# A change to a kernel

A Trainium2 kernel in raw Bass. Each change is traced through the code before it is run; then its result is given, and at the end why.

## The inputs

From the reference program:

~~~python
D_MODEL = 1024
BATCH = 1
SEQ = 1024
DEPTH = 2
GRID_W = 64
CTX_LEN = 256
EPS = 1e-6
ATTN_QBLOCK = 128
ROPE_BASE = 10000.0
MLA_HEADS = 8
MLA_Q_RANK = 384
MLA_KV_RANK = 256
MLA_NOPE = 64
MLA_ROPE = 32
MLA_V = 64
ROPE_PAIRS = MLA_ROPE // 4
MLSTM_HEADS = 4
MLSTM_DH = 128
MLSTM_CONV = 3
MLSTM_CHUNK = 64
GLA_HEADS = 4
GLA_DK = 64
GLA_DV = 128
GLA_GATE_RANK = 16
GLA_TAU = 16.0
GLA_CHUNK = 64
NA_HEADS = 8
NA_DH = 64
NA_KH = 8
NA_KW = 16
BRANCH_A = MLA_HEADS * MLA_V
BRANCH_B = MLSTM_HEADS * MLSTM_DH
BRANCH_C = GLA_HEADS * GLA_DV
BRANCH_D = NA_HEADS * NA_DH
EVEN_SPLITS = (MLA_Q_RANK, MLA_KV_RANK, MLA_ROPE, BRANCH_B, BRANCH_B, BRANCH_B, BRANCH_B, 4 * MLSTM_HEADS, BRANCH_A + BRANCH_B)
ODD_SPLITS = (GLA_HEADS * GLA_DK, GLA_HEADS * GLA_DK, BRANCH_C, 2 * GLA_GATE_RANK, BRANCH_D, BRANCH_D, BRANCH_D, BRANCH_C + BRANCH_D)
EVEN_IN = sum(EVEN_SPLITS)
ODD_IN = sum(ODD_SPLITS)
DEPTH_2 = 1
N_MEM = 256
MEM_HEADS = 4
MEM_HEAD_DIM = 128
LRU_BLOCK = 64
def setup_inputs(seed=0):
    out = dict(first_inputs(seed))
    for name, value in second_inputs(seed + 1).items():
        if name != "x":
            out[name + "_2"] = value
    return out
def setup_inputs(seed=0):
    import zlib
    import numpy as np
    out = dict(_drawn_inputs(seed))
    spreads = {}
    factors = {'l0_norm': 5.104,
     'l0_b_mod': 2.871,
     'l0_mla_q_norm': 8.0,
     'l0_mla_w_uq': 4.925,
     'l0_mla_kv_norm': 8.0,
     'l0_mlstm_conv_b': 8.0,
     'l0_mlstm_b_i': 8.0,
     'l0_mlstm_norm': 6.343,
     'l1_norm': 3.585,
     'l1_b_mod': 3.457,
     'l1_gla_norm': 7.071,
     'l1_na_rpb': 8.0,
     'g_mix_2': 2.896,
     'b_gate_2': 23.756,
     'conv_b_2': 2.951,
     'b_rg_a_2': 57.2,
     'b_rg_x_2': 54.913,
     'rel_bias_2': 8.0,
     'g_mem_2': 8.0,
     'g_mlp_2': 4.398}
    for name, (base, spread) in spreads.items():
        noise = np.random.default_rng([zlib.crc32(name.encode()), seed]).standard_normal(out[name].shape)
        drawn = base * np.exp(spread * noise) if base else spread * noise
        out[name] = __import__('jax').numpy.asarray(drawn.astype(out[name].dtype))
    for name, factor in factors.items():
        out[name] = (out[name] * factor).astype(out[name].dtype)
    return out
~~~

## The kernel

This version passes the check below. Parts that the changes do not touch are left out, as marked.

~~~python
import math
from contextlib import ExitStack
import numpy as np
import concourse.bass as bass
from concourse import mybir
F32 = mybir.dt.float32
ALU = mybir.AluOpType
ACT = mybir.ActivationFunctionType
AX = mybir.AxisListType.X
P = 128
D = 1024
KD = D // P
NCTX, NLAT = 256, 1024
T = NCTX + NLAT
# ... lines 15 to 17 left out
WORDS = 51200
KV_WEIGHTS = 7680 + 5120 + 2560 + 1280 + 6400 + 3072
class Memory:
    whole, top = None, 0
# ... lines 22 to 24 left out
    Memory.spent, Memory.spent_by = Memory.sems, Memory.held
    Memory.sems, Memory.held = [], ExitStack()
# ... lines 27 to 31 left out
    Memory.spent, Memory.spent_by = [], None
class Stage:
# ... lines 34 to 40 left out
        Memory.top = self.bottom
        return self.stack.__exit__(*e)
    def sb(self, name, shape, dt=F32):
        words = 1
        for n in shape[1:]:
            words *= n
        a = Memory.whole[0:shape[0], Memory.top:Memory.top + words]
        Memory.top += -(-words // 8) * 8
        assert Memory.top <= WORDS, (self.name, name, Memory.top)
        dims = " ".join(f"d{n}" for n in range(len(shape) - 1))
        return a.rearrange(f"p ({dims}) -> p {dims}", **{f"d{n}": w for n, w in enumerate(shape[1:])})
    def ps(self, name, shape, dt=F32):
        return self.stack.enter_context(self.nc.psum_tensor(f"{self.name}_{name}", shape, dt))
    def sem(self, name):
        self.sems.append(Memory.held.enter_context(self.nc.semaphore(f"{self.name}_{name}")))
        Memory.sems.append(self.sems[-1])
        return self.sems[-1]
    def queue_sem(self, name):
        return Memory.kept.enter_context(self.nc.semaphore(f"{self.name}_{name}"))
    def go_to(self, at):
        assert Memory.top <= at, (Memory.top, at)
        Memory.top = at
# ... lines 63 to 66 left out
def column_sums(nc, bank, acc, ones, tiles):
    for t in tiles:
        last = nc.tensor.matmul(bank[:, t:t + 1], acc[:, t * P:(t + 1) * P], ones[:, 0:1], start=True, stop=True)
    return last
def spread(nc, bank, rcol, ident, tiles):
    for a, t in enumerate(tiles):
        last = nc.tensor.matmul(bank[:, a * P:(a + 1) * P], rcol[:, t:t + 1].broadcast_to([P, P]), ident[:], start=True, stop=True)
    return last
# ... lines 75 to 78 left out
def modulation(nc, name, io, mod, gain, H, rcol, ones, ident, eps):
    NC = NB = 4
    with Stage(nc, name) as s:
# ... lines 82 to 84 left out
        sq, total = s.sb("sq", [P, 2, T]), s.sb("total", [P, T])
# ... lines 86 to 88 left out
        acc = s.ps("acc", [P, 2, 512])
# ... lines 90 to 93 left out
        hsq, added, ssum, rooted = (s.sem(c) for c in ("hsq", "added", "ssum", "rooted"))
        in_sem, zeroed, silued = s.sem("in"), s.sem("zeroed"), s.sem("silued")
        w_ready = [s.sem(f"w_ready{i}") for i in range(NC)]
        mm_done, copied, turned = s.sem("mm_done"), s.sem("copied"), s.sem("turned")
# ... lines 98 to 149 left out
        def _(dve):
            nc.vector.memset(sc[:], 0.0).then_inc(zeroed, 1)
            def add(k):
                dve.wait_ge(hsq, k + 1)
                dve.drain()
                nc.vector.tensor_tensor(total[:], total[:], sq[:, k % 2, :], ALU.add).then_inc(added, 1)
            def copy(c):
                dve.wait_ge(mm_done, c + 1)
                if c >= 2:
                    dve.wait_ge(turned, c - 1)
                nc.vector.tensor_copy(part[:, c % 2, :], acc[:, c % 2, :]).then_inc(copied, 1)
# ... lines 161 to 170 left out
            nc.vector.reciprocal(rcol[:, 0:TT], rcol[:, 0:TT])
# ... lines 172 to 174 left out
            for v in range(2):
                nc.vector.tensor_tensor(mod[:, 0:2 * KD, v], col[:, :, v], b[:, 0:2 * KD], ALU.add)
# ... lines 177 to 183 stand in the diff
        steps += [("up", f + 1, j) for j in range(KD)]
        steps += [("down", f, j) for j in range(KD)]
    NS = len(steps)
    last_up = max(n for n, st in enumerate(steps) if st[0] == "up")
    ups = [sum(1 for st in steps[:n] if st[0] == "up") for n in range(NS + 1)]
    downs = [n - ups[n] for n in range(NS + 1)]
    ends = [(half, j) for half in range(2) for j in range(KD)]
# ... lines 191 to 221 stand in the diff
            for j in range(NS - last_up - NB, KD):
                sp.dma_start(x[:, j, :], io["w_mlp_out"][(3 * KD + j) * P:(3 * KD + j + 1) * P, :]).then_inc(end_ready[j], 16)
            for n, (half, k) in enumerate(ends):
                sp.wait_ge(fin, n + 1)
                sp.dma_start(io["out"][k * P:(k + 1) * P, half * 512:half * 512 + 512],
                             acc[:, k, half * 512:half * 512 + 512]).then_inc(out, 16)
# ... lines 228 to 255 stand in the diff
                    pe.wait_ge(end_ready[j], 16)
                if n < 6:
                    pe.wait_ge(added, downs[NS] - 3 + n // 2)
                else:
                    pe.wait_ge(end_add, n - 5)
                for k in range(KD):
                    if n == 0:
                        pe.wait_ge(squared, 3 * KD + k + 1)
                    last = nc.tensor.matmul(bank(n % 6), x[:, j, k * P:(k + 1) * P], hid[:, 1, k, half * 512:half * 512 + 512],
                                            start=k == 0, stop=k == KD - 1)
                last.then_inc(end_mm, 1)
            def sums_of(half):
                pe.wait_ge(sq_add, (KD - 1) * (half + 1))
                if half == 0:
                    pe.wait_ge(added, downs[NS])
# ... lines 271 to 273 left out
                last.then_inc(ssum, 1)
            def spread_out(half):
                pe.wait_ge(rinvd, half + 1)
                spread(nc, bank(6 + half), rcol, ident, range(4 * half, 4 * half + 4)).then_inc(spreaded, 1)
# ... lines 278 to 283 left out
                end_step(n)
            sums_of(1)
# ... lines 286 to 291 stand in the diff
                    if ups[n] >= 2:
                        act.wait_ge(squared, ups[n] - 1)
                    nc.scalar.activation(ev[:, ups[n] % 2, :], prod[:, n % NB, :], ACT.Relu).then_inc(relued, 1)
            def root(half):
                act.wait_ge(ssum, half + 1)
                nc.scalar.activation(rcol[:, 4 * half:4 * half + 4], bank(7)[:, 0:4], ACT.Sqrt, bias=eps, scale=1.0 / D).then_inc(rooted, 1)
            for n, (half, j) in enumerate(ends):
                act.wait_ge(end_add, n + 1)
                if n == 0:
                    nc.scalar.activation(ev[:, 0, 0:1], eps, ACT.Sqrt)
# ... lines 302 to 304 left out
                nc.scalar.activation(sq[:, j % 2, :] if j else total[:, o:o + 512], acc[:, j, o:o + 512], ACT.Square).then_inc(sqd, 1)
                if n == 9:
                    root(0)
# ... lines 308 to 319 stand in the diff
                    nc.vector.tensor_tensor(hid[:, f % 2, j, :], ev[:, ups[n] % 2, :], ev[:, ups[n] % 2, :],
                                            ALU.mult).then_inc(squared, 1)
                else:
                    dve.wait_ge(mm_done, n + 1)
                    nc.vector.tensor_tensor(acc[:, j, :], prod[:, n % NB, :], acc[:, j, :], ALU.add).then_inc(added, 1)
            def add_square(n):
                half, j = ends[n]
                o = half * 512
                if j:
                    dve.wait_ge(sqd, n + 1)
                    dve.drain()
                    nc.vector.tensor_tensor(total[:, o:o + 512], total[:, o:o + 512], sq[:, j % 2, :], ALU.add).then_inc(sq_add, 1)
            def inverse(half):
                dve.wait_ge(rooted, half + 1)
# ... lines 334 to 340 stand in the diff
            for n, (half, j) in enumerate(ends):
                dve.wait_ge(end_mm, n + 1)
                to = acc[:, j, half * 512:half * 512 + 512]
                nc.vector.tensor_tensor(to, bank(n % 6), to, ALU.add).then_inc(end_add, 1)
                if n:
                    add_square(n - 1)
# ... lines 347 to 350 left out
            add_square(15)
# ... lines 352 to 356 left out
def gemm_tm(nc, name, x, kt, t0, tn, w_dram, n, out_dram):
    with Stage(nc, name) as s:
        w = s.sb("w", [P, kt, n])
        ev = s.sb("ev", [P, 2, n])
        cols = chunks(0, n)
        prod = s.ps("prod", [P, 2, len(cols) * 512])
# ... lines 363 to 391 left out
    def __init__(self, q, keys, vt, out, bias=None):
        self.q, self.keys, self.vt, self.out, self.bias = q, keys, vt, out, bias
# ... lines 394 to 414 left out
def mla_block(nc, name, U, H, io, v_dram, a_dram, n_dram, f_dram, o_dram, mod, gain, rcol, mod1, ones, ident, eps, ahead):
    TILES, CH, evc = mla_stream()
    NT, NCH, NW, NE = len(TILES), len(CH), 7, 2
# ... lines 418 to 440 left out
    scale = 96 ** -0.5
    with Stage(nc, name) as s:
# ... lines 443 to 447 left out
        RING, K, V = 0, 7680, 7680 + 5120
        QS = V + 2560
        LAT = QS + 1280
# ... lines 451 to 456 left out
        lat = part(LAT, 5, T)
        uqw, ukw, uvw = part(WM, 8, 384), part(WM + 3072, 4, 256), part(WM + 4096, 4, 256)
        tab = part(WM + 5120, T)
        sq, rinv = part(K, 2, T), part(K + 2560, T)
        t1, ev = part(V, T), part(V + T, NE, 512)
# ... lines 462 to 467 left out
        banks = s.ps("banks", [P, 8, 512])
# ... lines 469 to 471 left out
        w_ready = [s.sem(f"w_ready{i}") for i in range(NW)]
# ... lines 473 to 475 left out
        misc_in, g_in, g_out, wm_in = (s.queue_sem(c) for c in ("misc_in", "g_in", "g_out", "wm_in"))
        biased, logged, g_max, floored = (s.sem(c) for c in ("biased", "logged", "g_max", "floored"))
        squared, summed, rooted, scaled, roped, kr_mm = (s.sem(c) for c in ("squared", "summed", "rooted", "scaled", "roped", "kr_mm"))
        spreaded, lifted, normed = s.sem("spreaded"), s.sem("lifted"), s.sem("normed")
# ... lines 480 to 486 left out
            def load_w(t):
                if t >= NW:
                    sp.wait_ge(chunked, end_of[t - NW])
                what, j = TILES[t]
                if what == "mod":
                    src = io["l1_w_mod"][j * P:(j + 1) * P, :] if j < 24 else io["l0_w_gate"][(j - 24) * P:(j - 23) * P, :]
                else:
                    src = io["l0_w_in"][l0_row(what, j):l0_row(what, j) + P, :]
                sp.dma_start(w[:, t % NW, :], src).then_inc(w_ready[t % NW], 16)
# ... lines 496 to 974 left out
def mlstm_block(nc, name, U, H, io, v_dram, a_dram, n_dram, f_dram, o_dram, mod, mod1, gain, rcol, ones, ident, eps, ahead, ahead_at):
    DH = 128
    scale = DH ** -0.5
    TILES, CH, fill = mlstm_stream()
    NT, NCH, NW, NO = len(TILES), len(CH), 4, 8
# ... lines 980 to 987 left out
    with Stage(nc, name) as s:
# ... lines 989 to 1001 left out
        EA, EX = s.sb("EA", [P, 3, 2, TT]), s.sb("EX", [P, 2, 3, 2, TT])
# ... lines 1003 to 1008 left out
        total, osq = flat[:, 0:T], flat[:, T:T + 1024].rearrange("p (a t) -> p a t", a=2)
# ... lines 1010 to 1012 left out
        banks = s.ps("banks", [P, 8, 512])
        w_ready = [s.sem(f"w_ready{i}") for i in range(NW)]
# ... lines 1015 to 1020 left out
        sgd, hmd, sqd, ssd, rooted, normed = (s.sem(c) for c in ("sgd", "hmd", "sqd", "ssd", "rooted", "normed"))
        h_in, osqd, added, ssum, rootc = (s.sem(c) for c in ("h_in", "osqd", "added", "ssum", "rootc"))
# ... lines 1023 to 1027 left out
            def load_w(t):
                if t >= NW:
                    if t - NW < NT:
                        sp.wait_ge(chunked, end_of[t - NW])
                    else:
                        sp.wait_ge(omm, 3 * (t - NW - NT + 1))
                if t < NT:
                    r = l0_row(*TILES[t])
                    src = io["l0_w_in"][r:r + P, :]
                else:
                    src = io["l0_w_out"][(t - NT) * P:(t - NT + 1) * P, :]
                sp.dma_start(w[:, t % NW, :], src).then_inc(w_ready[t % NW], 16)
# ... lines 1040 to 1453 left out
            def add_square(n):
                o, wd = T3[n % 3]
                dve.wait_ge(osqd, n + 1)
                nc.vector.tensor_tensor(total[:, o:o + wd], total[:, o:o + wd], osq[:, n % 2, 0:wd], ALU.add).then_inc(added, 1)
# ... lines 1458 to 1485 left out
def gla_layer(nc, name, U, H, io, nq_dram, nk_dram, nv_dram, z_dram, osum, mod1, gain, rcol, ident):
# ... lines 1487 to 1489 left out
    NT = CH[-1][0] + 1
    NA = end_of[8]
    NW, NP, NE = 3, 4, 2
# ... lines 1493 to 1498 left out
    lat = [n >= 2 for _, n, _ in slots]
    early, NB = range(NA, NA + 2), NA + 2
# ... lines 1501 to 1503 left out
    with Stage(nc, name) as s:
# ... lines 1505 to 1520 left out
        ev = s.sb("ev", [P, NE, 512])
# ... lines 1522 to 1524 left out
        prod = s.ps("prod", [P, NP, 512])
        const_in, zeroed = s.sem("const_in"), s.sem("zeroed")
        w_ready = [s.sem(f"w_ready{i}") for i in range(NW)]
        chunked, evicted = s.sem("chunked"), s.sem("evicted")
        stored = [s.sem(f"stored{i}") for i in range(NE)]
        spreaded, lifted, normed = s.sem("spreaded"), s.sem("lifted"), s.sem("normed")
# ... lines 1531 to 1548 left out
        def load_w(sp, j):
            if j >= NW:
                sp.wait_ge(chunked, end_of[j - NW])
            sp.dma_start(w[:, j % NW, :], io["l1_w_in"][j * P:(j + 1) * P, :]).then_inc(w_ready[j % NW], 16)
# ... lines 1553 to 1610 left out
        def _(pe):
# ... lines 1612 to 1632 left out
            def outputs(i):
                ch, n, c = slots[i]
                hp, d = chains[ch]
                OU = GL[:, 2 + i % 2, :]
# ... lines 1637 to 1721 left out
        def _(dve):
# ... lines 1723 to 1796 left out
            def state(i):
                ch, n, c = slots[i]
                hp, d = chains[ch]
                OU = GL[:, 2 + i % 2, :]
# ... lines 1801 to 1808 left out
                for h in range(2):
                    r = slice(64 * h, 64 * h + 64)
                    up = OU[r, 256 + h * P:256 + (h + 1) * P]
# ... lines 1812 to 1865 left out
def l2_stream():
    proj = lambda g: [(what, 2 * g + j) for what in ("dq", "dk", "dv") for j in range(2)]
    gates = [("bg", n) for n in range(24)]
# ... lines 1869 to 1881 left out
    for f in fills:
        a, b = first[at], end[at + len(f) - 1]
# ... lines 1884 to 1890 stand in the diff
    chunk_end = {t: end_of[n] for t, n in tile_at.items()}
    NT, NCH = len(TILES), len(CH)
    NW, NE = 4, 3
# ... lines 1894 to 1900 left out
    scale = 64 ** -0.5
    mscale = P ** -0.5
    SUMUP = (50, 54)
    with Stage(nc, name) as s:
        w = s.sb("w", [P, NW, D])
        ev = s.sb("ev", [P, NE, 512])
        yl = s.sb("yl", [P, 6, NLAT])
# ... lines 1908 to 1914 stand in the diff
            n = math.prod(dims)
            names = " ".join(f"d{i}" for i in range(len(dims)))
            return area[:, o:o + n].rearrange(f"p ({names}) -> p {names}", **{f"d{i}": d for i, d in enumerate(dims)})
        ODD, EVEN, BIAS, LATE = 0, 6144, 12288, 12288 + 2560
        qb, kb = [part(b, 2, NLAT) for b in (EVEN, ODD)], [part(b + 2048, 2, NLAT) for b in (EVEN, ODD)]
        vb = [part(b + 4096, 8, 256) for b in (EVEN, ODD)]
        qm = part(ODD, 4, NLAT)
        bias, bias2 = part(BIAS, 8, 256), part(BIAS + 2048, 4, P)
        sco, pr = part(LATE, 2, 2, 256), part(LATE + 512 * 2, 2, 2, 256)
        gt, xc, r, ig, av, tn = (part(ODD + NLAT * i, NLAT) for i in range(6))
        x, g1 = part(LATE, 1032), part(LATE + 1032, NLAT)
# ... lines 1926 to 1933 left out
        oT = part(EVEN, 4, NLAT)
        ob = part(EVEN + 4096, 4, 12, 66)
        cw, cs, ctot = (part(EVEN + 4096 + 3168 + o, 4, n) for o, n in ((0, 12), (48, 12), (96, 4)))
# ... lines 1937 to 1943 stand in the diff
        chunked, evicted = s.sem("chunked"), s.sem("evicted")
        stored = [s.sem(f"stored{i}") for i in range(NE)]
        const_in, tabled, tab_copied, filled = (s.sem(c) for c in ("const_in", "tabled", "tab_copied", "filled"))
        gn_in, spreaded, unormed = (s.sem(c) for c in ("gn_in", "spreaded", "unormed"))
        lam_exp, lam_done = s.sem("lam_exp"), s.sem("lam_done")
        conved, squared, polyed, rg, sig, gsig, expd, doubled, rooted, lru_done = (
            s.sem(c) for c in ("conved", "squared", "polyed", "rg", "sig", "gsig", "expd", "doubled", "rooted", "lru_done"))
        scored, maxed, exped, normed, trans, copied, pv, oev = (
# ... lines 1952 to 1958 stand in the diff
        y_tr, y_copied, gate_sig, yprod, merged, oprod, oadd = (
            s.sem(c) for c in ("y_tr", "y_copied", "gate_sig", "yprod", "merged", "oprod", "oadd"))
# ... lines 1961 to 1968 left out
        def _(sp):
            def load_w(t):
                if NW <= t:
# ... lines 1972 to 1981 stand in the diff
                    row = {"x": 0, "gt": 6, "dq": 12, "dk": 18, "qm": 24, "bg": 28}
                    if what in row:
                        src = io["w_in"][(row[what] + j) * P:(row[what] + j + 1) * P, :]
                    else:
                        src = io[{"dv": "w_in_v", "mk": "w_mem_k", "mv": "w_mem_v"}[what]][j * P:(j + 1) * P, :]
                elif t < NT + 16:
                    j, half = divmod(t - NT, 2)
                    dst, src = w[:, t % NW, 0:768], io["w_y"][j * P:(j + 1) * P, half * 768:half * 768 + 768]
                else:
                    j = t - NT - 16
                    src = io["w_out"][j * P:(j + 1) * P, :]
                sp.dma_start(dst, src).then_inc(w_ready[t % NW], 16)
            def store(n):
                e, j, o = ev_of[n], CH[n][2], CH[n][3]
                sp.wait_ge(evicted, n + 1)
                sp.dma_start(gates_dram[j * P:(j + 1) * P, o:o + 512], ev[:, e % NE, :]).then_inc(stored[e % NE], 16)
# ... lines 1998 to 2003 stand in the diff
            sp.dma_start(H[:, 0:3, 0:256], io["w_rg_a"].rearrange("p (a c) -> p a c", a=3)).then_inc(const_in, 16)
            sp.dma_start(H[:, 3:6, 0:256], io["w_rg_x"].rearrange("p (a c) -> p a c", a=3)).then_inc(const_in, 16)
            sp.dma_start(bgate[:], io["b_gate"]).then_inc(const_in, 16)
            load_w(2)
            for n in range(NCH):
                t = CH[n][0]
                if n == first_of[t]:
                    load_w(t + NW - 1)
# ... lines 2012 to 2017 left out
            gv = gates_dram.rearrange("(b j p) t -> j p b t", b=3, p=P)
            for j in range(2):
# ... lines 2020 to 2033 stand in the diff
            pool.dma_start(hot, io["rel_hot"]).then_inc(hot_in, 16)
            pool.wait_ge(tab_copied, 3)
            pool.dma_start(dt_dram, res).then_inc(dt_out, 16)
            pool.wait_ge(dt_out, 16)
            for h in range(12):
                pool.dma_start(rep_dram[h:h + 1, :].rearrange("a (q y) -> (a q) y", y=384),
                               dt_dram[h:h + 1, h // 4 * 384:h // 4 * 384 + 384].broadcast_to([P, 384])).then_inc(rep_out, 16)
            pool.wait_ge(rep_out, 16 * 12)
            pool.wait_ge(filled, 1)
            for g in range(2):
                for h in range(4):
                    src = bass.AP(rep_dram.tensor, (4 * g + h) * P * 384 + 127, [[383, P], [1, 256]])
                    pool.dma_start(bias[:, 4 * g + h, :], src).then_inc(bias_in, 16)
# ... lines 2047 to 2050 left out
            for i in range(48):
# ... lines 2052 to 2055 left out
                if g == 0:
                    pool.dma_start(od_dram[u * P:(u + 1) * P, cols], src).then_inc(od_out[i % 4], 16)
# ... lines 2058 to 2073 left out
        def _(pe):
            def chunk(n):
# ... lines 2076 to 2083 left out
                for a in range({"dv": 2, "mv": 2}.get(what, 1)):
                    for k in range(KD):
                        wk = w[:, t % NW, k * P:(k + 1) * P]
                        if what == "dv":
# ... lines 2088 to 2091 left out
                            lat = U[:, k, NCTX:T]
# ... lines 2093 to 2229 left out
            def branch_products(n):
# ... lines 2231 to 2233 left out
                if half == 0:
                    for tt in (t, t + 1):
                        pe.wait_ge(w_ready[tt % NW], 16 * (tt // NW + 1))
                if n == 0:
                    pe.wait_ge(evicted, NCH)
                if n >= 2:
                    pe.wait_ge(merged, n - 1)
                wl, wo = w[:, t % NW, :], w[:, (t + 1) % NW, :]
                bk = 3 * (n % 2)
                for k in range(6):
                    nc.tensor.matmul(banks[:, bk, :], wl[:, k * P:(k + 1) * P], yl[:, k, o:o + 512], start=k == 0, stop=k == 5)
# ... lines 2245 to 2249 left out
                    last = nc.tensor.matmul(banks[:, bk + 1, :], wo[:, 512 + k * P:512 + (k + 1) * P], ydT[:, k, o:o + 512],
                                            start=k == 0, stop=k == 1)
# ... lines 2252 to 2278 stand in the diff
                t, what, j, o = CH[n]
                act.wait_ge(chunked, n + 1)
                src = prod[:, n % 2, :]
# ... lines 2282 to 2285 left out
                elif what == "gt":
# ... lines 2287 to 2321 left out
            def recurrence(i):
# ... lines 2323 to 2325 left out
                nc.scalar.activation(ig, banks[:, 4:6, :].rearrange("p a t -> p (a t)"), ACT.Sigmoid,
                                     bias=par[:, i, 6:7]).then_inc(sig, 1)
# ... lines 2328 to 2344 left out
            def soft(i):
# ... lines 2346 to 2350 left out
                for hh in range(2):
                    if g < 3:
                        last = nc.scalar.activation(pr[:, i % 2, hh, 0:nk], sco[:, i % 2, hh, 0:nk], ACT.Exp,
                                                    bias=osb[:, i % 4, hh, 64:65], scale=1.0, accum_out=osb[:, i % 4, hh, 65:66])
                    else:
                        last = nc.scalar.activation(pr[:, i % 2, hh, :], S[:, i % 2, hh * 256:hh * 256 + 256], ACT.Exp,
                                                    bias=nm[:, i % 2, hh:hh + 1], scale=mscale, accum_out=sums[:, i % 2, hh:hh + 1])
# ... lines 2358 to 2361 left out
            nc.scalar.activation(lam[:, 1, :], lam[:, 1, :], ACT.Exp, scale=-1.0).then_inc(lam_exp, 1)
# ... lines 2363 to 2384 left out
            for j in range(KD):
                act.wait_ge(g_in[j % 2], 16 * (j // 2 + 1))
                for b in range(3):
                    last = nc.scalar.activation(gy[:, j % 2, b, :], gy[:, j % 2, b, :], ACT.Sigmoid,
                                                bias=bgate[:, b * KD + j:b * KD + j + 1])
# ... lines 2390 to 2406 stand in the diff
                l0, e, z, z2, acc = (lam[:, n, :] for n in range(5))
                dve.wait_ge(const_in, 16 * 5)
# ... lines 2409 to 2411 left out
                nc.vector.reciprocal(z, z)
# ... lines 2413 to 2416 left out
                nc.vector.memset(acc, 1.0 / 19)
# ... lines 2418 to 2432 left out
            def table_copy(c):
                o, n = ((0, 512), (512, 512), (1024, 128))[c]
                dve.wait_ge(tabled, c + 1)
                nc.vector.tensor_scalar(res[:, o:o + n], O[0:12, c % 2, 0:n], 8.0, None, ALU.mult).then_inc(tab_copied, 1)
# ... lines 2437 to 2465 left out
            def highest(i):
# ... lines 2467 to 2481 left out
                for hh in range(2):
                    b = bias2[:, 2 * j + hh, :] if g == 2 else bias[:, 4 * g + 2 * j + hh, 256 - nk:256]
                    nc.vector.tensor_tensor_reduce(
                        out=sco[:, i % 2, hh, 0:nk], in0=S[:, hh, 0:nk], in1=b,
                        scale=scale, scalar=-3.0e38, op0=ALU.add, op1=ALU.max, accum_out=mx[:, i % 2, hh:hh + 1])
# ... lines 2487 to 2519 left out
            def combine_rest(c):
# ... lines 2521 to 2534 left out
                nc.vector.reciprocal(ctot, ctot[:])
                dve.drain()
                for t in range(4):
# ... lines 2538 to 2544 stand in the diff
                dve.wait_ge(spreaded, half + 1)
                cols = slice(NCTX + 512 * half, NCTX + 512 * half + 512)
                for kk in range(KD):
                    nc.vector.scalar_tensor_tensor(out=U[:, kk, cols], in0=H[:, kk, cols], scalar=gn[:, 2, kk:kk + 1],
# ... lines 2549 to 2569 left out
            for m in range(4):
                f, half = divmod(m, 2)
                dve.wait_ge(y_tr, m + 1)
                nc.vector.tensor_copy(ydT[:, f, half * 512:half * 512 + 512], O[:, m % 2, :]).then_inc(y_copied, 1)
            for n in range(16):
                j, half = divmod(n, 2)
                o, bk = half * 512, 3 * (n % 2)
                dve.wait_ge(yprod, n + 1)
# ... lines 2578 to 2581 left out
                dve.drain()
                nc.vector.tensor_tensor(g[0], g[0], g[1], ALU.add)
# ... lines 2584 to 2611 stand in the diff
    ws = min(max(r - 4, 0), 8)
    return ws - s0, ws - r + 7
def na_block(nc, name, U, H, io, nq_dram, nk_dram, nv_dram, z_dram, osum, mod1, rcol, ones, ident, eps):
# ... lines 2615 to 2618 left out
    keys = [NCTX + n for n in wide]
# ... lines 2620 to 2628 left out
    NO, NW, GATE0 = 8, 3, 8
    with Stage(nc, name) as s:
# ... lines 2631 to 2634 left out
        gl, gf, gm = s.sb("gl", [P, 4]), s.sb("gf", [P, KD]), s.sb("gm", [P, KD])
# ... lines 2636 to 2650 left out
        total = flat[:, 0:2048].rearrange("p (a t) -> p a t", a=2)
        sq = early[:, 0:2048].rearrange("p (a i t) -> p a i t", a=2, i=2)
        msq = early[:, 3584:3584 + 2048].rearrange("p (k t) -> p k t", k=KD)
        lhs = s.sb("lhs", [97, P])
        banks = s.ps("banks", [P, 8, 512])
# ... lines 2656 to 2659 left out
        w_ready = [s.sem(f"w_ready{i}") for i in range(NW)]
        osqd, osum1, grooted, ginv, zsil, ygla = (
            s.sem(c) for c in ("osqd", "osum1", "grooted", "ginv", "zsil", "ygla"))
# ... lines 2663 to 2666 left out
        omm, oadd, sqd, added, ssum, rooted, msqd, msum, mrooted, minv, mspread = (
# ... lines 2668 to 2675 left out
        def _(sp):
# ... lines 2677 to 2680 left out
            def load_w(j):
                if j >= NW:
                    sp.wait_ge(omm, 2 * (j - NW + 1))
                sp.dma_start(w[:, j % NW, :], io["l1_w_out"][j * P:(j + 1) * P, :]).then_inc(w_ready[j % NW], 16)
# ... lines 2685 to 3051 left out
def lower_layers(nc, io, scratch, H, U, rcol, ones, ident, eps):
    with Stage(nc, "lower") as s:
# ... lines 3054 to 3056 left out
        ahead, ahead_at = [s.sem(f"ahead{i}") for i in range(2)], Memory.top + KV_WEIGHTS
# ... lines 3058 to 3060 left out
        with Stage(nc, "odd") as s1:
# ... lines 3062 to 3065 left out
            na_block(nc, "na", U, H, io, nqd, nkd, nvd, zd, osum[:], mod1, rcol, ones, ident, eps[:])
def program(nc, io, stop=None):
    def scratch(name, shape):
        return nc.dram_tensor(f"scratch_{name}", list(shape), F32, kind="Internal").ap()
    Memory.held, Memory.kept, Memory.sems, Memory.top = ExitStack(), ExitStack(), [], 0
    with Memory.kept, nc.sbuf_tensor("sbuf", [P, WORDS], F32) as whole, \
            Stage(nc, "keep") as s:
        Memory.whole = whole
        H = s.sb("H", [P, KD, T])
        U = s.sb("U", [P, KD, T])
        ones, ident, eps = s.sb("ones", [P, P]), s.sb("ident", [P, P]), s.sb("eps", [P, 1])
# ... lines 3077 to 3086 stand in the diff
def tile_fm(w, mult=2):
    K, M = w.shape
# ... lines 3089 to 3202 left out
    io = {n[3:]: nc.dram_tensor(n, list(v.shape), mybir.dt.from_np(v.dtype), kind="ExternalInput").ap()
          for n, v in arrays.items()}
# ... lines 3205 to 3208 left out
~~~

## The check

Each version is built for the chip and then run in the instruction-level simulator with its race detector on. The run must end, and the outputs must be finite and agree with the reference within bounds. A version can fail by a data race, a semaphore race, a deadlock, NaN or inf, wrong values, a read of memory that it has not written, or a refusal by the build. The simulator fills memory that was never written with NaN and refuses most reads of bytes that still belong to an earlier tile.

## Change 1, to the kernel above

~~~diff
--- before.py
+++ after.py
@@ -177,7 +177,7 @@
             dve.drain()
             for v in range(2):
                 nc.vector.scalar_tensor_tensor(out=gain[:, :, v], in0=mod[:, KD:2 * KD, v], scalar=1.0, in1=g[:], op0=ALU.add, op1=ALU.mult)
-def mlp_block(nc, name, U, H, io, rcol, ones, ident, eps):
+def mlp_block(nc, name, U, H, io, rcol, ones, ident, eps, ahead, ahead_at, last_squares, banks):
     NB = 4
     steps = [("up", 0, j) for j in range(KD)]
     for f in range(3):
@@ -191,31 +191,34 @@
     x = U[:, :, NCTX:T]
     acc = H[:, :, NCTX:T]
     with Stage(nc, name) as s:
+        s.go_to(ahead_at)
         w = s.sb("w", [P, NB, KD * P])
-        ev = s.sb("ev", [P, 2, NLAT])
+        ev, total = s.sb("ev", [P, 2, NLAT]), s.sb("total", [P, NLAT])
         hid = s.sb("hid", [P, 2, KD, NLAT])
-        total, sq = s.sb("total", [P, NLAT]), s.sb("sq", [P, 2, 512])
-        g, gf = s.sb("g", [P, KD]), s.sb("gf", [P, KD])
-        prod = s.ps("prod", [P, NB, NLAT])
+        sq = s.sb("sq", [P, 2, 512])
+        gf = s.sb("gf", [P, KD])
+        prod = banks[:].rearrange("p (a b) t -> p a (b t)", b=2)
         bank = lambda n: prod[:, n // 2, (n % 2) * 512:(n % 2) * 512 + 512]
         w_ready = [s.sem(f"w_ready{b}") for b in range(NB)]
         end_ready = [s.sem(f"end_ready{j}") for j in range(KD)]
-        g_in, spreaded, normed = s.sem("g_in"), s.sem("spreaded"), s.sem("normed")
+        g_in, g, spreaded, normed = s.sem("g_in"), s.sb("g", [P, KD]), s.sem("spreaded"), s.sem("normed")
+        tail_add, tail_sq, tail_sum, tail_ssum, tail_root, tail_inv = (
+            s.sem(c) for c in ("tail_add", "tail_sq", "tail_sum", "tail_ssum", "tail_root", "tail_inv"))
         mm_done, relued, squared, added = (s.sem(c) for c in ("mm_done", "relued", "squared", "added"))
         end_mm, end_add, sqd, sq_add, ssum, rooted, rinvd, fin, out = (
             s.sem(c) for c in ("end_mm", "end_add", "sqd", "sq_add", "ssum", "rooted", "rinvd", "fin", "out"))
         block = s.block()
         @block.sync
         def _(sp):
+            sp.dma_start(g[:], io["g_mlp"]).then_inc(g_in, 16)
+            sp.dma_start(gf[:], io["g_final"]).then_inc(g_in, 16)
             for n, (kind, f, j) in enumerate(steps):
-                if n >= NB:
-                    sp.wait_ge(mm_done, n - NB + 1)
+                if n < NB:
+                    continue
+                sp.wait_ge(mm_done, n - NB + 1)
                 rows = slice((f * KD + j) * P, (f * KD + j + 1) * P)
                 src = io["w_mlp_in"][rows, :] if kind == "up" else io["w_mlp_out"][rows, :]
                 sp.dma_start(w[:, n % NB, :], src).then_inc(w_ready[n % NB], 16)
-                if n == 0:
-                    sp.dma_start(g[:], io["g_mlp"]).then_inc(g_in, 16)
-                    sp.dma_start(gf[:], io["g_final"]).then_inc(g_in, 16)
                 if n >= last_up + NB:
                     j = n - last_up - NB
                     sp.dma_start(x[:, j, :], io["w_mlp_out"][(3 * KD + j) * P:(3 * KD + j + 1) * P, :]).then_inc(end_ready[j], 16)
@@ -228,28 +231,45 @@
             sp.wait_ge(out, 16 * 2 * KD)
         @block.tensor
         def _(pe):
-            for half in range(2):
-                spread(nc, bank(6 + half), rcol, ident, range(4 * half, 4 * half + 4)).then_inc(spreaded, 1)
+            def products(n, half):
+                kind, f, j = steps[n]
+                o = half * 512
+                for k in range(KD):
+                    if kind == "up":
+                        if n == 0 and half:
+                            pe.wait_ge(normed, k + 1)
+                        rhs = x[:, k, o:o + 512]
+                    else:
+                        if j == 0 and half == 0:
+                            pe.wait_ge(squared, f * KD + k + 1)
+                        rhs = hid[:, f % 2, k, o:o + 512]
+                    last = nc.tensor.matmul(prod[:, n % NB, o:o + 512], w[:, n % NB, k * P:(k + 1) * P], rhs,
+                                            start=k == 0, stop=k == KD - 1)
+                if half:
+                    last.then_inc(mm_done, 1)
+            pe.wait_ge(ahead[0], 16)
+            products(0, 0)
+            pe.wait_ge(tail_sum, 1)
+            column_sums(nc, bank(6)[:, 0:8], last_squares, ones, range(4)).then_inc(tail_ssum, 1)
+            pe.wait_ge(ahead[1], 16)
+            products(1, 0)
+            pe.wait_ge(tail_inv, 1)
+            spread(nc, bank(7), rcol, ident, range(4, 8)).then_inc(spreaded, 1)
+            products(0, 1)
+            products(1, 1)
             for n, (kind, f, j) in enumerate(steps):
-                pe.wait_ge(w_ready[n % NB], 16 * (n // NB + 1))
-                if n >= NB:
+                if n < 2:
+                    continue
+                if n < NB:
+                    pe.wait_ge(ahead[n], 16)
+                else:
+                    pe.wait_ge(w_ready[n % NB], 16 * (n // NB))
                     if steps[n - NB][0] == "up":
                         pe.wait_ge(relued, ups[n - NB + 1])
                     else:
                         pe.wait_ge(added, downs[n - NB + 1])
-                for o in (0, 512):
-                    for k in range(KD):
-                        if kind == "up":
-                            if n == 0:
-                                pe.wait_ge(normed, o // 512 * KD + k + 1)
-                            rhs = x[:, k, o:o + 512]
-                        else:
-                            if j == 0 and o == 0:
-                                pe.wait_ge(squared, f * KD + k + 1)
-                            rhs = hid[:, f % 2, k, o:o + 512]
-                        last = nc.tensor.matmul(prod[:, n % NB, o:o + 512], w[:, n % NB, k * P:(k + 1) * P], rhs,
-                                                start=k == 0, stop=k == KD - 1)
-                last.then_inc(mm_done, 1)
+                for half in range(2):
+                    products(n, half)
             def end_step(n):
                 half, j = ends[n]
                 if half == 0:
@@ -286,6 +306,10 @@
             spread_out(1)
         @block.scalar
         def _(act):
+            act.wait_ge(tail_add, 1)
+            nc.scalar.activation(sq[:, 0, :], acc[:, KD - 1, 512:1024], ACT.Square).then_inc(tail_sq, 1)
+            act.wait_ge(tail_ssum, 1)
+            nc.scalar.activation(rcol[:, 4:8], bank(6)[:, 0:4], ACT.Sqrt, bias=eps, scale=1.0 / D).then_inc(tail_root, 1)
             for n, (kind, f, j) in enumerate(steps):
                 if kind == "up":
                     act.wait_ge(mm_done, n + 1)
@@ -308,12 +332,16 @@
             root(1)
         @block.vector
         def _(dve):
+            nc.vector.tensor_tensor(acc[:, KD - 1, 512:1024], bank(7), acc[:, KD - 1, 512:1024], ALU.add).then_inc(tail_add, 1)
+            dve.wait_ge(tail_sq, 1)
+            nc.vector.tensor_tensor(last_squares, last_squares, sq[:, 0, :], ALU.add).then_inc(tail_sum, 1)
+            dve.wait_ge(tail_root, 1)
+            nc.vector.reciprocal(rcol[:, 4:8], rcol[:, 4:8]).then_inc(tail_inv, 1)
             dve.wait_ge(g_in, 32)
-            for half in range(2):
-                dve.wait_ge(spreaded, half + 1)
-                for k in range(KD):
-                    nc.vector.scalar_tensor_tensor(out=x[:, k, half * 512:half * 512 + 512], in0=acc[:, k, half * 512:half * 512 + 512],
-                                                   scalar=g[:, k:k + 1], in1=bank(6 + half), op0=ALU.mult, op1=ALU.mult).then_inc(normed, 1)
+            dve.wait_ge(spreaded, 1)
+            for k in range(KD):
+                nc.vector.scalar_tensor_tensor(out=x[:, k, 512:1024], in0=acc[:, k, 512:1024],
+                                               scalar=g[:, k:k + 1], in1=bank(7), op0=ALU.mult, op1=ALU.mult).then_inc(normed, 1)
             for n, (kind, f, j) in enumerate(steps):
                 if kind == "up":
                     dve.wait_ge(relued, ups[n] + 1)
@@ -334,7 +362,7 @@
                 nc.vector.reciprocal(rcol[:, 4 * half:4 * half + 4], rcol[:, 4 * half:4 * half + 4]).then_inc(rinvd, 1)
             def finish(half, k):
                 if k == 0:
-                    dve.wait_ge(spreaded, 3 + half)
+                    dve.wait_ge(spreaded, 2 + half)
                 to = acc[:, k, half * 512:half * 512 + 512]
                 nc.vector.scalar_tensor_tensor(out=to, in0=to, scalar=gf[:, k:k + 1], in1=bank(6 + half), op0=ALU.mult,
                                                op1=ALU.mult).then_inc(fin, 1)
@@ -1884,7 +1912,7 @@
         fill += [range(a + k * (b - a) // 16, a + (k + 1) * (b - a) // 16) for k in range(16)]
         at += len(f)
     return tiles, CH, first, end, fill
-def latent_block(nc, name, U, H, io, gates_dram, od_dram, dt_dram, rep_dram, rcol, ones, ident, eps):
+def latent_block(nc, name, U, H, io, gates_dram, od_dram, dt_dram, rep_dram, rcol, ones, ident, eps, ahead, banks):
     TILES, CH, first_of, end_of, fill = l2_stream()
     units = l2_units()
     tile_at = {t: n for n, t in enumerate(TILES)}
@@ -1908,7 +1936,7 @@
         area = s.sb("area", [P, 12288 + 2560 + 2056])
         par, spc, lam = s.sb("par", [P, 6, 8]), s.sb("spc", [P, 3, 6]), s.sb("lam", [P, 6, 6])
         bgate = s.sb("bgate", [P, 24])
-        gn = s.sb("gn", [P, 3, KD])
+        gn = s.sb("gn", [P, 4, KD])
         small = s.sb("small", [P, 4, 2, 2])
         mx, nm, sums, rinv = (small[:, i] for i in range(4))
         def part(o, *dims):
@@ -1937,7 +1965,6 @@
         dm = U[:, :, 0:256]
         ydT = part(EVEN + 4096, 2, NLAT)
         gy = part(ODD, 2, 3, NLAT)
-        banks = s.ps("banks", [P, 8, 512])
         r1 = banks[:, 0:2, :]
         prod, S, TR, O = banks[:, 0:2], banks[:, 2:4], banks[:, 4:6], banks[:, 6:8]
         w_ready = [s.sem(f"w_ready{i}") for i in range(NW)]
@@ -1952,7 +1979,9 @@
             s.sem(c) for c in ("scored", "maxed", "exped", "normed", "trans", "copied", "pv", "oev"))
         hot_in, dt_out, rep_out, bias_in, o_in = (s.queue_sem(c) for c in ("hot_in", "dt_out", "rep_out", "bias_in", "o_in"))
         total = prT[:].rearrange("p a t -> p (a t)")
-        osqd, added, ssum, rootc = (s.sem(c) for c in ("osqd", "added", "ssum", "rootc"))
+        osqd, added, ssum, rootc, rinvd = (s.sem(c) for c in ("osqd", "added", "ssum", "rootc", "rinvd"))
+        late_in = [s.sem(f"late_in{j}") for j in range(4)]
+        w_out = [w[:, (NT + 16 + j) % NW, :] if j < 4 else yl[:, j - 4, :] for j in range(KD)]
         od_out = [s.queue_sem(f"od_out{i}") for i in range(4)]
         low_sem, cexp, combined = s.sem("low"), s.sem("cexp"), s.sem("combined")
         g_in = [s.sem(f"g_in{i}") for i in range(2)]
@@ -1972,10 +2001,8 @@
                     before = t - NW
                     if before < NT:
                         sp.wait_ge(chunked, end_of[before])
-                    elif before < NT + 16:
+                    else:
                         sp.wait_ge(yprod, 2 * ((before - NT) // 2 + 1))
-                    else:
-                        sp.wait_ge(oprod, 2 * (before - NT - 16 + 1))
                 dst = w[:, t % NW, :]
                 if t < NT:
                     what, j = TILES[t]
@@ -1998,6 +2025,7 @@
             load_w(0)
             sp.dma_start(gn[:, 0, :], io["final_norm"]).then_inc(gn_in, 16)
             sp.dma_start(gn[:, 1, :], io["g_mix"]).then_inc(gn_in, 16)
+            sp.dma_start(gn[:, 3, :], io["g_mlp"]).then_inc(gn_in, 16)
             sp.dma_start(par[:], io["lru_par"].rearrange("(i p) c -> p i c", p=P)).then_inc(const_in, 16)
             sp.dma_start(lam[:, 0, :], io["lam"]).then_inc(const_in, 16)
             load_w(1)
@@ -2020,14 +2048,19 @@
                 sp.dma_start(gy[:, j], gv[j]).then_inc(g_in[j], 16)
             for j in range(KD):
                 for t in (NT + 2 * j, NT + 2 * j + 1):
-                    if t + NW - 1 < NT + 24:
+                    if t + NW - 1 < NT + 20:
                         load_w(t + NW - 1)
                 if j + 2 < KD:
                     sp.wait_ge(merged, 2 * (j + 1))
                     sp.dma_start(gy[:, j % 2], gv[j + 2]).then_inc(g_in[j % 2], 16)
-            for t in range(NT + 16, NT + 24):
-                if t + NW - 1 < NT + 24:
-                    load_w(t + NW - 1)
+            load_w(NT + 19)
+            sp.wait_ge(yprod, 16)
+            for j in range(4, KD):
+                sp.dma_start(w_out[j], io["w_out"][j * P:(j + 1) * P, :]).then_inc(late_in[j - 4], 16)
+            for j in range(4):
+                sp.wait_ge(oprod, KD + j + 1)
+                n = (NT + 16 + j) % NW
+                sp.dma_start(w_out[j], io["w_mlp_in"][n * P:(n + 1) * P, :]).then_inc(ahead[n], 16)
         @block.gpsimd
         def _(pool):
             pool.dma_start(lhs, io["rel_bias"]).then_inc(hot_in, 16)
@@ -2252,27 +2285,37 @@
                 last.then_inc(yprod, 1)
             for n in range(16):
                 branch_products(n)
+            def half_norm_sums():
+                pe.wait_ge(added, KD - 1)
+                column_sums(nc, banks[:, 2], total, ones, range(4)).then_inc(ssum, 1)
+            def half_norm_spread():
+                pe.wait_ge(rinvd, 1)
+                spread(nc, banks[:, 3], rcol, ident, range(4)).then_inc(spreaded, 1)
             for n in range(16):
-                j, half = divmod(n, 2)
+                half, j = divmod(n, KD)
                 t = NT + 16 + j
-                if half == 0:
+                if half == 0 and j < 4:
                     pe.wait_ge(w_ready[t % NW], 16 * (t // NW + 1))
+                elif half == 0:
+                    pe.wait_ge(late_in[j - 4], 16)
                 if n >= 2:
                     pe.wait_ge(oadd, n - 1)
+                if n == 10:
+                    half_norm_sums()
+                if n == 12:
+                    half_norm_spread()
                 for k in range(KD):
-                    if n < 2:
-                        pe.wait_ge(merged, 2 * k + half + 1)
-                    last = nc.tensor.matmul(O[:, n % 2, :], w[:, t % NW, k * P:(k + 1) * P],
+                    if n == 0:
+                        pe.wait_ge(merged, 2 * k + 1)
+                    if n == KD and k == 0:
+                        pe.wait_ge(merged, 16)
+                    last = nc.tensor.matmul(O[:, n % 2, :], w_out[j][:, k * P:(k + 1) * P],
                                             U[:, k, NCTX + half * 512:NCTX + half * 512 + 512], start=k == 0, stop=k == KD - 1)
                 last.then_inc(oprod, 1)
                 if n == 0:
                     for b in range(2):
                         last = spread(nc, r1[:, b], rcol, ident, range(4 * b, 4 * b + 4))
                     last.then_inc(spreaded, 1)
-            for half in range(2):
-                pe.wait_ge(added, 13 + half)
-                last = column_sums(nc, banks[:, 2], total, ones, range(4 * half, 4 * half + 4))
-            last.then_inc(ssum, 1)
         @block.scalar
         def _(act):
             def evict(n):
@@ -2390,17 +2433,18 @@
                 last.then_inc(gate_sig, 1)
             for e in range(NE):
                 act.wait_ge(stored[e], 16 * sum(1 for i in ev_of.values() if i % NE == e))
-            for n in range(16):
-                j, half = divmod(n, 2)
+            for n in range(15):
+                half, j = divmod(n, KD)
                 act.wait_ge(oadd, n + 1)
                 if n == 0:
                     nc.scalar.activation(lam[:, 0, 0:1], eps, ACT.Sqrt)
-                if n >= 4:
-                    act.wait_ge(added, n - 3)
+                if n >= 3:
+                    act.wait_ge(added, n - 2 - (n - 2) // KD)
                 nc.scalar.activation(ev[:, n % 2, :] if j else total[:, half * 512:half * 512 + 512],
                                      H[:, j, NCTX + half * 512:NCTX + half * 512 + 512], ACT.Square).then_inc(osqd, 1)
-            act.wait_ge(ssum, 1)
-            nc.scalar.activation(rcol[:, 0:8], banks[:, 2, 0:8], ACT.Sqrt, bias=eps, scale=1.0 / D).then_inc(rootc, 1)
+                if n == 9:
+                    act.wait_ge(ssum, 1)
+                    nc.scalar.activation(rcol[:, 0:4], banks[:, 2, 0:4], ACT.Sqrt, bias=eps, scale=1.0 / D).then_inc(rootc, 1)
         @block.vector
         def _(dve):
             def softplus():
@@ -2538,7 +2582,7 @@
                     last = nc.vector.tensor_tensor(dm[:, 4 * c + t, :].rearrange("p (h c) -> p h c", h=4), ob[:, t, 0:4, 0:64],
                                                    ctot[:, t, :].rearrange("p (h o) -> p h o", o=1).broadcast_to([P, 4, 64]), ALU.mult)
                 last.then_inc(combined, 1)
-            dve.wait_ge(gn_in, 32)
+            dve.wait_ge(gn_in, 48)
             nc.vector.tensor_tensor(gn[:, 2, :], gn[:, 0, :], gn[:, 1, :], ALU.mult)
             dve.drain()
             for half in range(2):
@@ -2584,28 +2628,39 @@
                 dve.drain()
                 nc.vector.tensor_tensor(U[:, j, NCTX + o:NCTX + o + 512], g[0], g[2], ALU.add).then_inc(merged, 1)
             def add_square(n):
-                o = n % 2 * 512
-                dve.wait_ge(osqd, n + 1)
-                nc.vector.tensor_tensor(total[:, o:o + 512], total[:, o:o + 512], ev[:, n % 2, :], ALU.add).then_inc(added, 1)
+                half, j = divmod(n, KD)
+                if j:
+                    o = half * 512
+                    dve.wait_ge(osqd, n + 1)
+                    nc.vector.tensor_tensor(total[:, o:o + 512], total[:, o:o + 512], ev[:, n % 2, :], ALU.add).then_inc(added, 1)
             def rescale(n):
-                j, half = divmod(n, 2)
+                half, j = divmod(n, KD)
                 to = H[:, j, NCTX + half * 512:NCTX + half * 512 + 512]
                 nc.vector.scalar_tensor_tensor(out=to, in0=to, scalar=gn[:, 0, j:j + 1], in1=r1[:, half, :], op0=ALU.mult, op1=ALU.mult)
+            def half_norm(k):
+                nc.vector.scalar_tensor_tensor(out=U[:, k, NCTX:NCTX + 512], in0=H[:, k, NCTX:NCTX + 512], scalar=gn[:, 3, k:k + 1],
+                                               in1=banks[:, 3, :], op0=ALU.mult, op1=ALU.mult)
             dve.wait_ge(spreaded, 3)
             rescale(0)
-            for n in range(16):
-                j, half = divmod(n, 2)
+            for n in range(15):
+                half, j = divmod(n, KD)
                 dve.drain()
                 dve.wait_ge(oprod, n + 1)
                 to = H[:, j, NCTX + half * 512:NCTX + half * 512 + 512]
                 nc.vector.tensor_tensor(to, O[:, n % 2, :], to, ALU.add).then_inc(oadd, 1)
-                if n + 1 < 16:
-                    rescale(n + 1)
-                if n >= 3:
+                rescale(n + 1)
+                if n:
                     add_square(n - 1)
-            add_square(15)
-            dve.wait_ge(rootc, 1)
-            nc.vector.reciprocal(rcol[:, 0:8], rcol[:, 0:8])
+                if n == 10:
+                    dve.wait_ge(rootc, 1)
+                    nc.vector.reciprocal(rcol[:, 0:4], rcol[:, 0:4]).then_inc(rinvd, 1)
+                if n >= 13:
+                    dve.wait_ge(spreaded, 4)
+                    for k in range(4 * (n - 13), 4 * (n - 12)):
+                        half_norm(k)
+            dve.drain()
+            add_square(14)
+        return total[:, 512:1024]
 NA_UNITS = [(2, 0, 2), (0, 0, 0), (3, 2, 2), (1, 0, 1), (4, 4, 2), (6, 8, 3), (5, 6, 2), (7, 8, 4)]
 NA_FIRST = {0: (0, 0), 1: (0, 2), 2: (0, 4), 3: (8, 12), 4: (8, 14)}
 def na_rows(s0, r):
@@ -3077,10 +3132,12 @@
         rcol = s.sb("rcol", [P, 16])
         lower_layers(nc, io, scratch, H, U, rcol, ones, ident, eps)
         retire_semaphores()
-        latent_block(nc, "lat", U, H, io, scratch("gates", [3 * D, NLAT]), scratch("od", [NLAT, 12 * 66]), scratch("dt", [12, 3 * 384]),
-                     scratch("dtrep", [12, P * 384]), rcol, ones, ident, eps[:])
+        ahead, ahead_at = [s.sem(f"ahead{i}") for i in range(4)], Memory.top
+        banks = s.ps("banks", [P, 8, 512])
+        last_squares = latent_block(nc, "lat", U, H, io, scratch("gates", [3 * D, NLAT]), scratch("od", [NLAT, 12 * 66]), scratch("dt", [12, 3 * 384]),
+                     scratch("dtrep", [12, P * 384]), rcol, ones, ident, eps[:], ahead, banks)
         free_spent()
-        mlp_block(nc, "mlp", U, H, io, rcol, ones, ident, eps[:])
+        mlp_block(nc, "mlp", U, H, io, rcol, ones, ident, eps[:], ahead, ahead_at, last_squares, banks)
         Memory.held.close()
 def _pad_cols(w, n):
     return np.concatenate([w, np.zeros((w.shape[0], n - w.shape[1]), w.dtype)], 1) if n > w.shape[1] else w
~~~

### Trace

1. Hunks in order.
- `mlp_block` gains `ahead`, `ahead_at`, `last_squares`, `banks`; `go_to(ahead_at)`; `total` moves before `hid`; `prod` becomes a view of the shared `banks`; six `tail_*` semaphores.
- mlp SP: tiles 0–3 are no longer loaded; `g`, `gf` load first.
- mlp PE: prologue with `products(0,0)`, `column_sums` into `bank(6)`, `products(1,0)`, `spread` into `bank(7)`; `w_ready` count becomes `16 * (n // NB)`.
- mlp ACT/DVE: tail add from `bank(7)`, square into `sq[:, 0]`, add into `last_squares`, root, reciprocal, norm of half 1 only; `finish` waits `2 + half`.
- `latent_block`: `gn` gets row 3; `banks` is passed in; new `rinvd`, `late_in`, `w_out` (four ring slots, four `yl` rows).
- latent SP: ring loads stop at NT+19; late loads into `yl`; MLP tiles prefetched on `ahead`.
- latent PE/ACT/DVE: order becomes `half, j = divmod(n, KD)`; half 0 is normed into `U`; step 15 is deferred; returns `total[:, 512:1024]`.
- `program`: allocates `ahead`, `ahead_at`, `banks`.

2. Latent SP ring loads. For j = 7, t = NT+14 and NT+15 load NT+17 and NT+18; `load_w(NT + 19)` follows. Its `before` is NT+15, so it waits `yprod >= 2*(7+1) = 16`, reachable with 16 `branch_products`. The late loads overwrite `yl[:, 0:4]` after `sp.wait_ge(yprod, 16)`, and the printed readers of `yl` are those products. Each row is 1024 wide, equal to D.

3. Prefetch into the ring. `w_out[j]` is last read at n = 8 + j, which brings `oprod` to 9 + j; the wait is `KD + j + 1`, the same number. Slot n = (NT+16+j) % 4 receives MLP tile n and signals `ahead[n]`. In mlp, `w` is the first allocation at `ahead_at`, shape [P, 4, 1024], the same words as latent `w`. Step n = 4 waits `w_ready[0] >= 16`, the first increment now. Consistent.

4. Latent PE output loop. n = 0 waits `merged >= 2k+1` for half 0 of U row k, produced at branch step 2k. n = 8 waits `merged >= 16`. `half_norm` overwrites U half 0 after `spreaded >= 4`; PE last read that half at n = 7, and the spread at n = 12 is a later matmul. The Trainium skill, "PSUM — Partial Sum Buffer", states that matmuls start and complete in program order, which closes this. `spreaded` was waited at 3 after the n = 0 spread, so the new spread gives 4. Banks 2 and 3 were last read in the merge, and PE has seen `merged >= 16` by n = 8.

5. `added` counts. `add_square(m)` increments only for j ≠ 0: m = 1..7 give 1..7, m = 9..14 give 8..13. ACT at n must know square n−2 is consumed: n = 3 waits 1; n = 9 waits 7 − 0 = 7; n = 10 waits 8 − 1 = 7 (m = 8 went to `total`); n = 11 waits 8; n = 14 waits 11, which is m = 12. All match. Does `add_square(1)` read `total` after ACT wrote it at n = 0? It waits `osqd >= 2`. Successive adds to `total` have `dve.drain()` between trips.

6. Cycle test. PE at n = 10 waits `added >= 7`: DVE trip 8 needs `oprod >= 9` and `osqd >= 8`, both free. ACT after n = 9 waits `ssum`; its n = 9 needs `oadd >= 10`, from `oprod >= 10`, issued before the sums. DVE trip 10 needs `oprod >= 11`, `osqd >= 10`, then `rootc`. PE at n = 12 waits `oadd >= 11` and `rinvd`, both from trip 10. PE n = 15 waits `oadd >= 14`, from trip 13, before the `spreaded` wait. No cycle. Bank 2: ACT reads it while PE writes banks 6/7, and the spread writes bank 3. ACT's root into `rcol[:, 0:4]` follows the n = 0 spread that read it, through `ssum`.

7. Handover. n = 15 is half 1, j = 7, written to `O[:, 1]` = bank 7; `rescale(15)` ran in trip 14. The mlp tail adds `bank(7)` = `prod[:, 3, 512:1024]` = bank 7, with no wait. That relies on the block end ordering the stages; `Stage.block` is left out. The spread into bank 7 waits `tail_inv`, later on DVE than the tail add. `column_sums` writes bank 6 columns 0–3 from `last_squares` tiles 0–3, and ACT writes `rcol[:, 4:8]`, which `spread(range(4, 8))` reads. Bank 6 and 7 are reused by step 3, after `products(0,1)` saw `normed >= 8`; ACT's bank 6 read precedes that through `tail_root`.

8. Where does `last_squares` lie in the mlp layout? Offsets in words from `ahead_at`. Latent: `w` 0–4096, `ev` 4096–5632, `yl` 5632–11776, then the omitted lines 1908–1909, `area` of 16904 words. `prT` is allocated in lines that are left out. Mlp: `w` 0–4096, `ev` 4096–6144, `total` 6144–7168, `hid` 7168–23552, `sq` 23552–24576, `gf` 24576–24584, `g` 24584–24592. `area` alone ends at 11776 + 16904 = 28680 or later, so `prT` lies either just before `area`, starting near 11776 inside `hid`, or past 28680, above everything in mlp. `par`, `gn` and `small` follow `area` directly, and only two lines stand between `yl` and `area`.

9. If it lies inside `hid`, is it overwritten before its last read? `last_squares` is last read by `column_sums`, which signals `tail_ssum`. `hid` is first written by DVE after `relued >= 1`, which needs `mm_done >= 1`, from `products(0,1)`, after `column_sums` on PE. Ordered. `sq[:, 0]` at 23552 and the unwaited DMAs of `g`, `gf` at 24576 fall inside the dead `area`, not in a 1024-word `prT` near 11776. No clash follows from the printed sizes.

10. Same-engine neighbours in the mlp tail. DVE: the tail add writes `acc[:, 7, 512:]`; the norm reads it after `tail_sq`, which follows `tail_add`. The add to `last_squares` follows latent writes across the stage end. The reciprocal waits `tail_root`. `normed` counts 1..8 and PE waits k + 1. In latent trip 14, `half_norm(4..7)` reads H half 0, written several drains earlier, and `gn[:, 3]` behind `gn_in >= 48`. Each DVE op has one PSUM input.

11. `spreaded` in mlp: one prologue spread, then `spread_out(0)` gives 2 and `spread_out(1)` gives 3, matching `2 + half`. Steps 2 and 3 drop no needed wait: banks 4, 5 are unused by the prologue, and x is complete after `normed >= 8`. ACT's relu of step 0 waits `mm_done >= 1`; step 0 sits in banks 0/1 while `products(1,1)` writes bank 3. PSUM: `banks` takes all eight after `lower_layers` has closed, and neither later stage allocates more.

12. Semaphores. Added: 4 `ahead`, 5 in latent, 6 in mlp. `ahead` is created after `retire_semaphores()`, so `free_spent()` concerns the earlier set. Latent SP never waits on the `ahead` DMAs before its block ends; mlp PE waits 16 on each before reading its slot, and nothing else touches those words.

13. Weighing. No printed line yields a fault: counts, banks and values agree. The riskiest new accesses are the prefetch crossing the stage end, closed by `pe.wait_ge(ahead[n], 16)`, and the unwaited read of bank 7, which rests on the omitted block end. The forecast is a pass.

Verdict before the run: it passes the check (chance of passing: 72 in 100).

### Result

The version passed the check.

## Why change 1 passed

A near version read memory that it had not written, or went out of bounds:

~~~text
RuntimeError: Attempt to read data for psum tensor mlp_prod (id: 10) accessed memory that's potentially conflicting with
  - lat_banks (line 53, 
~~~

From that version to this one:

~~~diff
--- before.py
+++ after.py
@@ -178,5 +178,5 @@
             for v in range(2):
                 nc.vector.scalar_tensor_tensor(out=gain[:, :, v], in0=mod[:, KD:2 * KD, v], scalar=1.0, in1=g[:], op0=ALU.add, op1=ALU.mult)
-def mlp_block(nc, name, U, H, io, rcol, ones, ident, eps, ahead, ahead_at, last_squares):
+def mlp_block(nc, name, U, H, io, rcol, ones, ident, eps, ahead, ahead_at, last_squares, banks):
     NB = 4
     steps = [("up", 0, j) for j in range(KD)]
@@ -198,5 +198,5 @@
         sq = s.sb("sq", [P, 2, 512])
         gf = s.sb("gf", [P, KD])
-        prod = s.ps("prod", [P, NB, NLAT])
+        prod = banks[:].rearrange("p (a b) t -> p a (b t)", b=2)
         bank = lambda n: prod[:, n // 2, (n % 2) * 512:(n % 2) * 512 + 512]
         w_ready = [s.sem(f"w_ready{b}") for b in range(NB)]
@@ -1913,5 +1913,5 @@
         at += len(f)
     return tiles, CH, first, end, fill
-def latent_block(nc, name, U, H, io, gates_dram, od_dram, dt_dram, rep_dram, rcol, ones, ident, eps, ahead):
+def latent_block(nc, name, U, H, io, gates_dram, od_dram, dt_dram, rep_dram, rcol, ones, ident, eps, ahead, banks):
     TILES, CH, first_of, end_of, fill = l2_stream()
     units = l2_units()
@@ -1966,5 +1966,4 @@
         ydT = part(EVEN + 4096, 2, NLAT)
         gy = part(ODD, 2, 3, NLAT)
-        banks = s.ps("banks", [P, 8, 512])
         r1 = banks[:, 0:2, :]
         prod, S, TR, O = banks[:, 0:2], banks[:, 2:4], banks[:, 4:6], banks[:, 6:8]
@@ -3135,8 +3134,9 @@
         retire_semaphores()
         ahead, ahead_at = [s.sem(f"ahead{i}") for i in range(4)], Memory.top
+        banks = s.ps("banks", [P, 8, 512])
         last_squares = latent_block(nc, "lat", U, H, io, scratch("gates", [3 * D, NLAT]), scratch("od", [NLAT, 12 * 66]), scratch("dt", [12, 3 * 384]),
-                     scratch("dtrep", [12, P * 384]), rcol, ones, ident, eps[:], ahead)
+                     scratch("dtrep", [12, P * 384]), rcol, ones, ident, eps[:], ahead, banks)
         free_spent()
-        mlp_block(nc, "mlp", U, H, io, rcol, ones, ident, eps[:], ahead, ahead_at, last_squares)
+        mlp_block(nc, "mlp", U, H, io, rcol, ones, ident, eps[:], ahead, ahead_at, last_squares, banks)
         Memory.held.close()
 def _pad_cols(w, n):
~~~

The most fragile place is the carry-over of PSUM bank 7. The last output product of `latent_block` (n = 15, half 1, j = 7) lands in `O[:, n % 2, :]`, which is bank 7. DVE's loop now stops at `range(15)`, so nothing in that stage evacuates it. The first DVE instruction of `mlp_block` reads it: `nc.vector.tensor_tensor(acc[:, KD - 1, 512:1024], bank(7), ...)`.

The rule comes from the check and the message: most reads of bytes that still belong to an earlier tensor are refused. Here `program` allocates `banks = s.ps("banks", [P, 8, 512])` once, and `prod = banks[:].rearrange("p (a b) t -> p a (b t)", b=2)` makes `bank(7)` a view of the tensor that the matmul wrote.

The near version kept `banks = s.ps(...)` inside `latent_block` and `prod = s.ps("prod", [P, NB, NLAT])` in `mlp_block`. The message shows a read of `mlp_prod` conflicting with `lat_banks`. It names no instruction; the code points to the tail add: it is DVE's first instruction, ACT's first waits on `tail_add`, and the first mlp matmul into bank 7, the `spread`, waits on `tail_inv`, so it reads bank 7 before any mlp matmul writes it. The passing kernel could keep two tensors because it wrote `bank(6 + half)` with `spread` before reading. What the near version would do on a chip is not run.

The trace in hindsight. Step 7 found the carried bank 7 but closed only its ordering, on the left-out block end; it never stated that the shared `banks` tensor makes the read legal.

Step 8 is false in "only two lines stand between `yl` and `area`": `area` follows `yl` directly, words 11776 to 28680, so no `prT` lies before it. Step 9's "`prT` near 11776" rests on that; `prT` is defined in left-out lines. Step 8's "omitted lines 1908–1909" are printed in the diff and hold `area` and `par`. Its either-or also overlooks that `prT` may be a `part` of `area`, so step 9's "No clash" with `sq`, `g` and `gf` is not shown by the printed code. Step 10's "Each DVE op has one PSUM input" is false: the reciprocals and the add into `last_squares` have none.

The pass settles, for the simulator, the stage-end ordering and that `last_squares` survives until `column_sums`.

To carry over. When a change defers the evacuation of a PSUM bank into the next stage, check that the reader addresses the same allocated tensor that the matmul wrote, not a new tensor over the same banks, and check what orders the two stages.
